# A change to a kernel

A Trainium2 kernel in raw Bass. Each change is traced through the code before it is run; then its result is given, and at the end why.

## The inputs

From the reference program:

~~~python
D_MODEL = 1024
BATCH = 1
SEQ = 256
DEPTH = 2
GRID_W = 64
CTX_LEN = 256
N_EVEN = (DEPTH + 1) // 2
N_ODD = DEPTH // 2
RMS_EPS = 1e-6
POOL_WIDTH = D_MODEL // 2
POOL_WINDOWS = (2, 4, 8, 16)
POOL_GROUP = POOL_WIDTH // len(POOL_WINDOWS)
HG_WIDTH = D_MODEL // 2
HG_HEAD_DIM = 128
HG_HEADS = HG_WIDTH // HG_HEAD_DIM
HG_CHUNK = 64
AB_IN = POOL_WIDTH + 5 * HG_WIDTH
AB_MIX = POOL_WIDTH + HG_WIDTH
ATT_HEAD_DIM = 128
ATT_HEADS = D_MODEL // ATT_HEAD_DIM
ATT_KV_HEADS = 2
ATT_GROUP = ATT_HEADS // ATT_KV_HEADS
ATT_IN = (ATT_HEADS + 2 * ATT_KV_HEADS) * ATT_HEAD_DIM
Q_BLOCK = 128
ROPE_THETA = 10000.0
FFN_HIDDEN = ((8 * D_MODEL + 3 * 256 - 1) // (3 * 256)) * 256
F32 = jnp.float32
CHUNK = 64
D_PLE = 256
N_EVEN_2 = (DEPTH + 1) // 2
N_ODD_2 = DEPTH // 2
D_FF = 2816
A_HEADS = 8
A_KV_HEADS = 2
A_GROUP = A_HEADS // A_KV_HEADS
A_HEAD_DIM = 64
A_WIDTH = A_HEADS * A_HEAD_DIM
A_KV_WIDTH = A_KV_HEADS * A_HEAD_DIM
A_WINDOW = 128
B_WIDTH = 512
B_BLOCKS = 8
def setup_inputs(seed=0):
    out = dict(first_inputs(seed))
    for name, value in second_inputs(seed + 1).items():
        if name != "x":
            out[name + "_2"] = value
    return out
def setup_inputs(seed=0):
    import zlib
    import numpy as np
    out = dict(_drawn_inputs(seed))
    spreads = {}
    factors = {'norm_g': 3.676,
     'hg_lower': 8.0,
     'hg_onorm_g': 8.0,
     'att_qnorm_g': 8.0,
     'att_knorm_g': 8.0,
     'ple_bg_2': 8.0,
     'a_sinks_2': 8.0,
     'b_conv_b_2': 4.898,
     'b_ba_2': 64.0,
     'b_bx_2': 45.448,
     'c_norm_g_2': 25.493}
    for name, (base, spread) in spreads.items():
        noise = np.random.default_rng([zlib.crc32(name.encode()), seed]).standard_normal(out[name].shape)
        drawn = base * np.exp(spread * noise) if base else spread * noise
        out[name] = jnp.asarray(drawn.astype(out[name].dtype))
    for name, factor in factors.items():
        out[name] = (out[name] * factor).astype(out[name].dtype)
    return out
~~~

## The kernel

This version passes the check below. Parts that the changes do not touch are left out, as marked.

~~~python
from contextlib import ExitStack
import numpy as np
import concourse.bass as bass
from concourse import mybir
F32 = mybir.dt.float32
U8 = mybir.dt.uint8
ALU = mybir.AluOpType
ACT = mybir.ActivationFunctionType
AX = mybir.AxisListType
P = 128
D = 1024
DT = D // P
T = 256
T2 = 2 * T
CTX, LAT, BOTH = slice(0, T), slice(T, T2), slice(0, T2)
CHUNK_COLS = 2048
SLOTS = 6
FF = 2816
FF_STEPS = FF // 256
FF_CHUNKS = 3 * FF_STEPS
RMS_EPS = 1e-6
LN_EPS = 1e-5
ALPHA2 = 2.0
ALPHA = ALPHA2 ** 0.5
HEADS = 4
LEVELS = 7
NCH = T2 // P
STAGES = [("ada0", 24), ("mix0_in", 12), ("mix0_out", 4), ("ffn0_lat", FF_CHUNKS), ("ffn0_ctx", FF_CHUNKS),
# ... lines 29 to 31 left out
START, _n = {}, 0
for _name, _count in STAGES:
    START[_name] = _n
    _n += _count
N_USES = _n
N_CHUNKS = N_USES - FF_CHUNKS
SMALL = {}
# ... lines 39 to 46 left out
SMALL_COLS = _at
G_MIX, SH_MIX, G_MIXOUT, G_FFN, SH_FFN, G_FFNOUT = range(6)
class Signals:
    def __init__(self, nc, stack, counts):
        self.nc, self.stack, self.counts = nc, stack, counts
        self.sems, self.raised, self.marks = {}, {}, {}
    def __getitem__(self, name):
        if name not in self.sems:
            self.sems[name] = self.stack.enter_context(self.nc.semaphore(name))
        return self.sems[name]
    def mark(self, name, key=None, by=1):
        self.raised[name] = self.raised.get(name, 0) + by
        self.marks[name, key] = self.raised[name]
        return by
    def at(self, name, key=None):
        return 1 if self.counts is None else self.counts[name, key]
class Order:
    def __init__(self, sem):
        self.sem, self.n = sem, 0
    def step(self):
        self.n += 1
        return 1
def bc(ap, shape):
    return ap.broadcast_to(shape)
def build(nc, stream, small, xt, consts, masks, extra, out, counts=None, stop=None, dbg=None):
    with ExitStack() as stack:
        sb = lambda name, shape, dt=F32: stack.enter_context(nc.sbuf_tensor(name, shape, dt))
        S = Signals(nc, stack, counts)
        ring = sb("ring", [P, SLOTS, CHUNK_COLS])
        X = sb("X", [P, DT, T2])
        H = sb("H", [P, DT, T2])
        SQ = sb("SQ", [P, DT, T2])
        RI = sb("RI", [P, T2])
        SM = sb("SM", [P, SMALL_COLS])
        CO = sb("CO", [P, 4 * P])
        M8 = sb("M8", [P, 2 * LEVELS * 256], U8)
        ARENA_COLS = 24832
        AR = sb("AR", [P, ARENA_COLS])
        CS = sb("CS", [P, DT, 2])
        MOD = sb("MOD", [P, 48, 2])
        GV = sb("GV", [P, 6, DT, 2])
        EPS = sb("EPS", [P, 3])
        TMP = sb("TMP", [P, 64])
        ZERO = sb("ZERO", [P, P])
        PS = stack.enter_context(nc.psum_tensor("PS", [P, 8, 512], F32))
        IDENT, ONES, ROPE, CAUSAL = (CO[:, i * P:(i + 1) * P] for i in range(4))
        sm = lambda name: SM[:, SMALL[name]]
        mod_of = lambda kind, k, s: GV[:, kind, k, s:s + 1]
        STREAM = {0: LAT, 1: CTX}
        arrived = [S[f"chunk_arrived_{i}"] for i in range(SLOTS)]
        multiplied = S["chunk_multiplied"]
        ffn_silu = S["ffn_silu"]
        ffn_gated = S["ffn_gated"]
        FFN_INDEX = {n: i for i, n in enumerate(k for k, _ in STAGES if k.startswith("ffn"))}
        def arena(at, *shape):
            n = int(np.prod(shape))
            assert at + n <= ARENA_COLS
            v = AR[:, at:at + n]
            if len(shape) == 1:
                return v
            names = "abcd"[:len(shape)]
            return v.rearrange(f"p ({' '.join(names)}) -> p {' '.join(names)}",
                               **{c: s for c, s in zip(names, shape)})
        MASKS = H.rearrange("p a b -> p (a b)")[:, 0:2 * LEVELS * 256]
        GATE = arena(22784, 2, 512)
        GATED = arena(23808, 2, 2, T)
        def need_chunk(eng, n):
            eng.wait_ge(arrived[n % SLOTS], 16 * (n // SLOTS + 1))
        def need_product(eng, n):
            eng.wait_ge(multiplied, n + 1)
        def pe_chunk_tokens_move(pe, n, x, cols, bank, width):
            need_chunk(pe, n)
            for j in range(2):
                o = PS[:, bank + j, 0:width] if width == T2 else PS[:, bank, j * T:(j + 1) * T]
                for k in range(DT):
                    ins = pe.matmul(o, ring[:, n % SLOTS, k * 256 + j * P:k * 256 + (j + 1) * P],
                                    x[:, k, cols], start=(k == 0), stop=(k == DT - 1))
            ins.then_inc(multiplied, 1)
        def pe_chunk_tokens_stay(pe, n, x, first, tiles, bank):
            need_chunk(pe, n)
            for t in range(tiles):
                for k in range(DT):
                    ins = pe.matmul(PS[:, bank + t // 2, (t % 2) * 256:(t % 2 + 1) * 256],
                                    x[:, k, first + t * P:first + (t + 1) * P],
                                    ring[:, n % SLOTS, k * 256:(k + 1) * 256],
                                    start=(k == 0), stop=(k == DT - 1))
            ins.then_inc(multiplied, 1)
        def pe_sum_features(pe, tag, src, width, bank=7):
            for k, a in enumerate(src):
                ins = pe.matmul(PS[:, bank, 0:width], ONES, a, start=(k == 0), stop=(k == len(src) - 1))
            ins.then_inc(S["feature_sums"], S.mark("feature_sums", tag))
        def pe_norm(pe, tag, cols):
            pe.wait_ge(S["squares"], S.at("squares", tag))
            pe_sum_features(pe, tag, [SQ[:, k, cols] for k in range(DT)], cols.stop - cols.start)
        def pe_ada(pe, layer):
            n0 = START[f"ada{layer}"]
            with pe.Fori(0, 24 // SLOTS) as r:
                for j in range(SLOTS):
                    pe.wait_ge(arrived[(n0 + j) % SLOTS], r * 16 + 16 * ((n0 + j) // SLOTS + 1))
                    for i in range(2):
                        for k in range(DT):
                            w = ring[:, (n0 + j) % SLOTS, k * 256 + i * P:k * 256 + (i + 1) * P]
                            ins = pe.matmul(PS[:, 6, bass.ds(r * (4 * SLOTS) + (4 * j + 2 * i), 2)], w, CS[:, k, :],
                                            start=(k == 0), stop=(k == DT - 1), skip_group_check=True)
                    ins.then_inc(multiplied, 1)
        def pe_ffn(pe, tag, x, cols):
            n0, c = START[tag], FFN_INDEX[tag]
            g0 = c * FF_STEPS
            def gate_up(d, na, more):
                for half, n in ((0, na), (1, na + 1)):
                    pe.wait_ge(arrived[n % SLOTS], more(16) + 16 * (n // SLOTS + 1))
                    for j in range(2):
                        for k in range(DT):
                            ins = pe.matmul(PS[:, 4 + 2 * d + half, j * T:(j + 1) * T],
                                            ring[:, n % SLOTS, k * 256 + j * P:k * 256 + (j + 1) * P],
                                            x[:, k, cols], start=(k == 0), stop=(k == DT - 1))
                    ins.then_inc(multiplied, 1)
            def down(d, n, last, more):
                pe.wait_ge(arrived[n % SLOTS], more(16) + 16 * (n // SLOTS + 1))
                for f in range(2):
                    for m in range(DT):
                        ins = pe.matmul(PS[:, m // 2, (m % 2) * T:(m % 2 + 1) * T],
                                        ring[:, n % SLOTS, f * D + m * P:f * D + (m + 1) * P],
                                        GATED[:, d, f, :], start=False, stop=(last and f == 1), skip_group_check=True)
                ins.then_inc(multiplied, 1)
            flat = lambda v: 0
            for b in range(4):
                pe.matmul(PS[:, b, 0:2], ZERO[:, :], ZERO[:, 0:2], start=True, stop=False, skip_group_check=True)
            gate_up(0, n0, flat)
            with pe.Fori(0, (FF_STEPS - 1) // 2) as r:
                for it in (1, 2):
                    more = lambda v: r * v
                    na = n0 + 3 * it - 1
                    gate_up(it % 2, na, more)
                    pe.wait_ge(ffn_gated, r * 2 + (g0 + it))
                    down((it - 1) % 2, na + 2, False, more)
            pe.wait_ge(ffn_gated, g0 + FF_STEPS)
            down((FF_STEPS - 1) % 2, n0 + FF_CHUNKS - 1, True, flat)
        def sp_load(sp, n, i, wait, slot):
            if wait is not None:
                sp.wait_ge(multiplied, wait)
            src = stream[bass.ds(i, 1), :, :].rearrange("o p n -> p (o n)")
            sp.dma_start(ring[:, slot, :], src).then_inc(arrived[slot], 16)
        def sp_stream(sp, first, count, shift):
            n = first
            while n < first + count and (n < SLOTS or (first + count - n) % SLOTS or n % SLOTS):
                sp_load(sp, n, n - shift, n + 1 - SLOTS if n >= SLOTS else None, n % SLOTS)
                n += 1
            rounds = (first + count - n) // SLOTS
            if rounds:
                with sp.Fori(0, rounds) as r:
                    for j in range(SLOTS):
                        sp_load(sp, n + j, r * SLOTS + (n + j - shift), r * SLOTS + (n + j + 1 - SLOTS), j)
        def act_rinv(act, order, tag, width, of, eps, bank=7):
            act.wait_ge(S["feature_sums"], S.at("feature_sums", tag))
            act.activation(RI[:, 0:width], PS[:, bank, 0:width], ACT.Ln, scale=1.0 / of, bias=EPS[:, eps:eps + 1]).then_inc(order.sem, order.step())
            act.wait_ge(order.sem, order.n)
            act.activation(RI[:, 0:width], RI[:, 0:width], ACT.Exp, scale=-0.5).then_inc(S["rinv"], S.mark("rinv", tag))
        def act_squares(act, tag, src, cols):
            act.activation(SQ[:, :, cols], src, ACT.Square).then_inc(S["squares"], S.mark("squares", tag))
        def act_ffn(act, tag):
            n0, g0 = START[tag], FFN_INDEX[tag] * FF_STEPS
            def step(d, na, more):
                act.wait_ge(multiplied, more(3) + na + 1)
                act.activation(GATE[:, d, :], PS[:, 4 + 2 * d, :], ACT.Silu).then_inc(ffn_silu, 1)
            step(0, n0, lambda v: 0)
            with act.Fori(0, (FF_STEPS - 1) // 2) as r:
                for it in (1, 2):
                    step(it % 2, n0 + 3 * it - 1, lambda v: r * (2 * v))
        def dve_ffn(dve, tag):
            n0, g0 = START[tag], FFN_INDEX[tag] * FF_STEPS
            def step(d, silu, nb, down, more):
                dve.wait_ge(ffn_silu, more(1) + silu)
                dve.wait_ge(multiplied, more(3) + nb + 1)
                if down is not None:
                    dve.wait_ge(multiplied, more(3) + down + 1)
                dve.tensor_tensor(GATED[:, d, :, :].rearrange("p a b -> p (a b)"), GATE[:, d, :],
                                  PS[:, 5 + 2 * d, :], ALU.mult).then_inc(ffn_gated, 1)
            flat = lambda v: 0
            step(0, g0 + 1, n0 + 1, None, flat)
            step(1, g0 + 2, n0 + 3, None, flat)
            with dve.Fori(0, (FF_STEPS - 3) // 2) as r:
                for it in (2, 3):
                    step(it % 2, g0 + it + 1, n0 + 3 * it, n0 + 3 * it - 2, lambda v: r * (2 * v))
            it = FF_STEPS - 1
            step(it % 2, g0 + it + 1, n0 + 3 * it, n0 + 3 * it - 2, flat)
        def rows(lo, hi):
            return bc(RI[:, lo:hi].unsqueeze(1), [P, DT, hi - lo])
        def dve_modulate(dve, order, tag, cols, g, sh, streams):
            dve.wait_ge(S["rinv"], S.at("rinv", tag))
            dve.tensor_tensor(SQ[:, :, cols], X[:, :, cols], rows(0, cols.stop - cols.start), ALU.mult).then_inc(order.sem, order.step())
            dve.wait_ge(order.sem, order.n)
            for s in streams:
                c = STREAM[s]
                for k in range(DT):
                    ins = dve.tensor_scalar(H[:, k, c], SQ[:, k, c], mod_of(g, k, s), mod_of(sh, k, s), ALU.mult, ALU.add)
                    if s != streams[-1] or k != DT - 1:
                        ins.then_inc(order.sem, order.step())
            ins.then_inc(S["normed"], S.mark("normed", tag))
        def dve_residual(dve, order, tag, y, g, s, ri=0):
            c = STREAM[s]
            dve.wait_ge(S["rinv"], S.at("rinv", tag))
            dve.tensor_tensor(SQ[:, :, c], y, rows(ri, ri + T), ALU.mult).then_inc(order.sem, order.step())
            dve.wait_ge(order.sem, order.n)
            for k in range(DT):
                ins = dve.scalar_tensor_tensor(out=X[:, k, c], in0=SQ[:, k, c], scalar=mod_of(g, k, s), in1=X[:, k, c],
                                               op0=ALU.mult, op1=ALU.add)
                if k < DT - 1:
                    ins.then_inc(order.sem, order.step())
            ins.then_inc(S["residual"], S.mark("residual", (tag, s)))
# ... lines 257 to 271 left out
        Q = arena(0, HEADS, T2)
        GS = arena(2048, HEADS, T2)
# ... lines 274 to 276 left out
        V = arena(12288, NCH, 512)
        A = arena(14336, HEADS, T2)
        U = arena(16384, HEADS, 2, T + 32)
        KT = arena(16384 + 2304, 2, 3, 512)
        ST = arena(16384 + 2304 + 3072, 2, 3, 512)
        INVC = arena(16384 + 2304, 4, T)
        SA = arena(16384 + 2304 + 1024, 2, T + 32)
        SB = arena(16384 + 2304 + 1024 + 576, 2, T + 32)
        E2 = SQ[:, :, :].rearrange("p (s a) n -> p s (a n)", s=2)
        W2 = H[:, :, :].rearrange("p (s a) n -> p s (a n)", s=2)
        STEPS = [(lv, d) for lv in range(LEVELS) for d in range(2)]
        ORD = [[0, 1, 2, 3], [1, 0, 3, 2]]
        def halves(ap, lv, which):
            return ap.rearrange("p (n two h) -> p n two h", two=2, h=1 << lv)[:, :, which, :]
# ... lines 291 to 372 left out
        def evac0(i):
            return ("taken_vector", i) if i in (8, 9, 10, 11) else ("taken_scalar", i)
# ... lines 375 to 564 left out
        AH, AKV = 8, 2
        QR = arena(0, AH, T)
        KR = arena(2048, AKV, T2)
        VV = arena(3072, NCH, AKV * P)
        RN = arena(4096, 6, T2)
        COS, SIN = arena(7168, T), arena(7424, T)
        RT = arena(7680, 2, T)
        PR = arena(8192, 2, T2)
        PT = arena(9216, 2, NCH, T)
        CAT1 = arena(11264, AH, T)
        NEGMAX, PSUM_OF, RECIP = (arena(13312 + 16 * i, 16) for i in range(3))
        UNITS = 2 * AH
        ROPE_BANKS = [6, 7, 0, 1, 2]
        QUERY_SCALE = float(P) ** -0.5
# ... lines 579 to 598 left out
            def scores(i):
                h, tt = i // 2, i % 2
                pe.wait_ge(S["rotated"], S.at("rotated", 0))
                pe.wait_ge(S["rotated"], S.at("rotated", 1 + h // 2))
                if i >= 2:
                    pe.wait_ge(S["probs"], S.at("probs", i - 2))
                pe.matmul(PS[:, 3 + i % 2, :], QR[:, h, tt * P:(tt + 1) * P], KR[:, h // 4, :], start=True, stop=True).then_inc(S["scores"], S.mark("scores", i))
            def values(i):
                h, tt = i // 2, i % 2
                pe.wait_ge(S["probs_scaled"], S.at("probs_scaled", i))
                if i >= 2:
                    pe.wait_ge(S["probs_turned"], S.at("probs_turned", i - 2))
                for st in range(NCH):
                    ins = pe.transpose(PS[:, 5 + i % 2, st * P:(st + 1) * P], PR[:, i % 2, st * P:(st + 1) * P], IDENT)
                ins.then_inc(S["turned"], S.mark("turned", i))
            def mix(h):
                pe.wait_ge(S["probs_turned"], S.at("probs_turned", 2 * h + 1))
                hp = h // 2
                if h % 2 == 0 and hp >= 2:
                    pe.wait_ge(S["heads_taken"], S.at("heads_taken", hp - 2))
                for st in range(NCH):
                    ins = pe.matmul(PS[:, (7, 0)[hp % 2], (h % 2) * T:(h % 2 + 1) * T], VV[:, st, (h // 4) * P:(h // 4 + 1) * P],
                                    PT[:, h % 2, st, :], start=(st == 0), stop=(st == NCH - 1))
                ins.then_inc(S["head_mixed"], S.mark("head_mixed", h))
# ... lines 623 to 649 left out
            def exps(i):
                act.wait_ge(S["neg_max"], S.at("neg_max", i))
                if i >= 2:
                    act.wait_ge(S["turned"], S.at("turned", i - 2))
                act.activation(PR[:, i % 2, :], PS[:, 3 + i % 2, :], ACT.Exp, bias=NEGMAX[:, i:i + 1],
                                      scale=QUERY_SCALE, accum_out=PSUM_OF[:, i:i + 1]).then_inc(S["probs"], S.mark("probs", i))
# ... lines 656 to 686 left out
            def maxima(i):
                dve.wait_ge(S["scores"], S.at("scores", i))
                dve.tensor_reduce(NEGMAX[:, i:i + 1], PS[:, 3 + i % 2, :], AX.X, ALU.max).then_inc(order.sem, order.step())
                dve.wait_ge(order.sem, order.n)
                dve.tensor_scalar(NEGMAX[:, i:i + 1], NEGMAX[:, i:i + 1], -QUERY_SCALE, None, ALU.mult).then_inc(S["neg_max"], S.mark("neg_max", i))
# ... lines 692 to 702 left out
        def take_heads(dve, hp):
            dve.wait_ge(S["head_mixed"], S.at("head_mixed", 2 * hp + 1))
            dve.tensor_copy(CAT1[:, 2 * hp:2 * hp + 2, :].rearrange("p a b -> p (a b)"), PS[:, (7, 0)[hp % 2], :]).then_inc(S["heads_taken"], S.mark("heads_taken", hp))
        ACC = PS[:, 0:4, :].rearrange("p b (m t) -> p (b m) t", t=T)
        XL = X[:, :, LAT]
        def pe_layernorm(pe, tag):
            pe.wait_ge(S["summed"], S.at("summed", tag))
            pe_sum_features(pe, (tag, "mean"), [X[:, k, LAT] for k in range(DT)], T)
            pe.wait_ge(S["centred"], S.at("centred", tag))
            pe_norm(pe, tag, LAT)
        def act_layernorm(act, order, tag):
            act.wait_ge(S["centred"], S.at("centred", tag))
            act_squares(act, tag, XL, LAT)
            act_rinv(act, order, tag, T, D, 1)
        def dve_layernorm(dve, order, tag, coef, g):
            dve.scalar_tensor_tensor(out=XL, in0=ACC, scalar=coef / ALPHA, in1=XL, op0=ALU.mult, op1=ALU.add).then_inc(S["summed"], S.mark("summed", tag))
            dve.wait_ge(S["feature_sums"], S.at("feature_sums", (tag, "mean")))
            mean = bc(PS[:, 7, 0:T].unsqueeze(1), [P, DT, T])
            dve.wait_ge(S["summed"], S.at("summed", tag))
            dve.scalar_tensor_tensor(out=XL, in0=mean, scalar=-1.0 / D, in1=XL, op0=ALU.mult, op1=ALU.add).then_inc(S["centred"], S.mark("centred", tag))
            dve.wait_ge(S["rinv"], S.at("rinv", tag))
            dve.tensor_tensor(SQ[:, :, LAT], XL, rows(0, T), ALU.mult).then_inc(order.sem, order.step())
            dve.wait_ge(order.sem, order.n)
            for k in range(DT):
                ins = dve.tensor_scalar(X[:, k, LAT], SQ[:, k, LAT], sm("ln_g")[:, g * 8 + k:g * 8 + k + 1],
                                        sm("ln_b")[:, g * 8 + k:g * 8 + k + 1], ALU.mult, ALU.add)
                if k < DT - 1:
                    ins.then_inc(order.sem, order.step())
            ins.then_inc(S["ln_out"], S.mark("ln_out", tag))
            dve.wait_ge(S["ln_out"], S.at("ln_out", tag))
        PEMB = arena(20736, 2, 2, T)
        def pe_ple(pe, l):
            n0 = START[f"ple{l}"]
            for i in range(4):
                pe_chunk_tokens_move(pe, n0 + i, X, LAT, i, T)
            need_chunk(pe, n0 + 4)
            pe.wait_ge(S["emb_loaded"], S.at("emb_loaded", l))
            for m in range(DT):
                for k in range(2):
                    ins = pe.matmul(PS[:, 4 + m // 2, (m % 2) * T:(m % 2 + 1) * T],
                                    ring[:, (n0 + 4) % SLOTS, k * D + m * P:k * D + (m + 1) * P], PEMB[:, l - 2, k, :],
                                    start=(k == 0), stop=(k == 1))
            ins.then_inc(multiplied, 1)
        def act_ple(act, order, l):
            for m in range(DT):
                need_product(act, START[f"ple{l}"] + m // 2)
                b = (l - 2) * 8 + m
                act.activation(SQ[:, m, LAT], ACC[:, m, :], ACT.Sigmoid, bias=sm("ple_bg")[:, b:b + 1]).then_inc(S["ple_gate"], S.mark("ple_gate", (l, m)))
        def dve_ple(dve, order, l):
            need_product(dve, START[f"ple{l}"] + 4)
            dve.wait_ge(S["ple_gate"], S.at("ple_gate", (l, DT - 1)))
            dve.tensor_tensor(SQ[:, :, LAT], SQ[:, :, LAT], PS[:, 4:8, :].rearrange("p b (m t) -> p (b m) t", t=T), ALU.mult).then_inc(order.sem, order.step())
            dve.wait_ge(order.sem, order.n)
            dve.tensor_tensor(XL, XL, SQ[:, :, LAT], ALU.add).then_inc(S["ple_out"], S.mark("ple_out", l))
            dve.wait_ge(S["ple_out"], S.at("ple_out", l))
        WH, KEYS = 8, 384
        KV = arena(0, 512)
        QW = arena(512, 4, T)
        BXR = arena(1536, 4, T)
        BX = arena(2560, 4, T)
        BG = arena(3584, 4, T)
        BIAS = arena(4608, WH, KEYS)
        SC = arena(7680, WH, KEYS)
        PTW = arena(10752, WH, KEYS)
        CAT2 = arena(13824, DT, T)
        GR, GI = arena(15872, 4, T), arena(16896, 4, T)
        LA, TH = arena(17920, 4, T), arena(18944, 4, T)
        WAX = H[:, 0:2, :].rearrange("p a (i n) -> p (a i) n", i=4)
        MW, NMW, ESW, SUMW, DENW = (arena(19968 + 16 * i, WH, 2) for i in range(5))
        SPL = arena(20048, 4, 4)
        flat = lambda ap: ap.rearrange("p a b -> p (a b)")
        def blocks(ap):
            return ap[:, :, 0:P], ap[:, :, P:KEYS]
        SCORE_BANKS = [7, 0, 1, 2]
# ... lines 777 to 946 left out
        QKV = arena(0, 24, T)
        QD, KD3, VD = QKV[:, 0:8, :], QKV[:, 8:16, :], QKV[:, 16:24, :]
        ZS = arena(6144, DH, T)
        RN3 = arena(8192, 8, T2)
        XI, XT = arena(8192, 4, T2), arena(10240, 4, T2)
        QG, KBG = arena(12288, DH, T), arena(14336, DH, T)
        DM = arena(16384, DH, T)
        LT = arena(18432, DH, T)
        AT = arena(20480, DH, T)
        ROWS = arena(22528, 2, T)
        GROW, BROW = ROWS[0:DH, 0, :], ROWS[0:DH, 1, :]
        W8 = arena(23040, 4, T)
        COLS = arena(24064, 2, 3, DH)
        NA = TMP[0:DH, 0:2]
        ZT, CT = SQ[:, 0:4, :], SQ[:, 4:8, :]
        VB, KDEC = (H[:, 4 * i:4 * i + 4, :].rearrange("p a (b n) -> p (a b) n", b=4) for i in range(2))
        OD = arena(0, DH, T)
        ST3 = arena(16384, DH * P)
        RV = arena(18432, 2, DH * P)
        NEGL = X[:, 0:4, CTX]
        def unit(i):
            return i // 4, slice((i % 4) * P, (i % 4 + 1) * P)
# ... lines 969 to 1223 left out
            def mask(lv, g):
                if lv:
                    dve.wait_ge(S["product"], S.at("product", (lv - 1, g)))
                m = bc(NEGL[:, lv // 2, (lv % 2) * P:(lv % 2 + 1) * P].unsqueeze(1), [P, 4, P])
                dve.tensor_tensor(by4(CT[:, g, :]), by4(lt4[:, g, :]), m, ALU.mult).then_inc(S["masked_l"], S.mark("masked_l", (lv, g)))
# ... lines 1229 to 1263 left out
        PARTS = ["mix0", "layer0", "mix1", "layer1", "preffn2", "mix2", "layer2", "preffn3", "mix3", "layer3"]
        AFTER = {"mix0": "mix0_out", "layer0": "ffn0_ctx", "mix1": "mix1_out", "layer1": "ffn1_lat", "preffn2": "ffn2",
                 "mix2": "mix2_out", "layer2": "ple2", "preffn3": "ffn4", "mix3": "mix3_out", "layer3": "ple3"}
        LASTUSE = START[AFTER[stop or "layer3"]] + dict(STAGES)[AFTER[stop or "layer3"]]
        go = lambda part: stop is None or PARTS.index(part) <= PARTS.index(stop)
        def dve_rest(dve, order):
# ... lines 1270 to 1274 left out
            dve_residual(dve, order, "mix1_post", ACC, G_MIXOUT, 0)
            dve.wait_ge(S["residual"], S.at("residual", ("mix1_post", 0)))
            if not go("layer1"):
                return
            dve_modulate(dve, order, "ffn1_pre", LAT, G_FFN, SH_FFN, (0,))
            dve_ffn(dve, "ffn1_lat")
            dve_residual(dve, order, "ffn1_lat", ACC, G_FFNOUT, 0)
            dve.wait_ge(S["residual"], S.at("residual", ("ffn1_lat", 0)))
            for l in (2, 3):
                if not go(f"preffn{l}"):
                    return
                dve_ffn(dve, f"ffn{2 * l - 2}")
# ... lines 1287 to 1295 left out
                dve_ffn(dve, f"ffn{2 * l - 1}")
# ... lines 1297 to 1317 left out
        def _(pe):
# ... lines 1319 to 1328 left out
            pe.wait_ge(S["normed"], S.at("normed", "ffn0_pre"))
            pe_ffn(pe, "ffn0_lat", H, LAT)
            pe_norm(pe, "ffn0_lat", LAT)
            pe.wait_ge(S["residual"], S.at("residual", ("ffn0_lat", 0)))
            pe_ffn(pe, "ffn0_ctx", H, CTX)
            pe_norm(pe, "ffn0_ctx", CTX)
            if not go("mix1"):
                return
            pe.wait_ge(S["residual"], S.at("residual", ("ffn0_ctx", 1)))
            pe_ada(pe, 1)
            pe_norm(pe, "mix1", BOTH)
# ... lines 1340 to 1344 left out
            pe.wait_ge(S["normed"], S.at("normed", "ffn1_pre"))
            pe_ffn(pe, "ffn1_lat", H, LAT)
# ... lines 1347 to 1349 left out
            pe.wait_ge(S["residual"], S.at("residual", ("ffn1_lat", 0)))
            pe_ffn(pe, "ffn2", X, LAT)
            pe_layernorm(pe, "ffn2")
            if not go("mix2"):
                return
            pe.wait_ge(S["ln_out"], S.at("ln_out", "ffn2"))
            pe_mix2(pe)
            pe_layernorm(pe, "mix2")
            if not go("layer2"):
                return
            pe.wait_ge(S["ln_out"], S.at("ln_out", "mix2"))
            pe_ffn(pe, "ffn3", X, LAT)
            pe_layernorm(pe, "ffn3")
            pe.wait_ge(S["ln_out"], S.at("ln_out", "ffn3"))
            pe_ple(pe, 2)
            if not go("preffn3"):
                return
            pe.wait_ge(S["ple_out"], S.at("ple_out", 2))
            pe_ffn(pe, "ffn4", X, LAT)
            pe_layernorm(pe, "ffn4")
            if not go("mix3"):
                return
            pe.wait_ge(S["ln_out"], S.at("ln_out", "ffn4"))
            pe_mix3(pe)
            pe_layernorm(pe, "mix3")
            if not go("layer3"):
                return
            pe.wait_ge(S["ln_out"], S.at("ln_out", "mix3"))
            pe_ffn(pe, "ffn5", X, LAT)
            pe_layernorm(pe, "ffn5")
            pe.wait_ge(S["ln_out"], S.at("ln_out", "ffn5"))
            pe_ple(pe, 3)
        @block.scalar
        def _(act):
            order = Order(S["scalar_order"])
            act.wait_ge(S["small_loaded"], S.at("small_loaded"))
            act.activation(CS[:, :, :], sm("cvec").rearrange("p (k s) -> p k s", s=2), ACT.Silu).then_inc(S["cond_silu"], S.mark("cond_silu"))
            act.wait_ge(S["lower_max"], S.at("lower_max"))
            act.activation(TMP[:, 32:48], TMP[:, 32:48], ACT.Exp).then_inc(S["lower_exp"], S.mark("lower_exp"))
# ... lines 1389 to 1395 left out
            if stop == "mix0":
                return
            act.wait_ge(S["residual"], S.at("residual", ("mix0_post", 1)))
            act_squares(act, "ffn0_pre", X[:, :, :], BOTH)
            act_rinv(act, order, "ffn0_pre", T2, D, 0)
            for s, tag in ((0, "ffn0_lat"), (1, "ffn0_ctx")):
                act_ffn(act, tag)
# ... lines 1403 to 1405 left out
            if not go("mix1"):
                return
            act.wait_ge(S["residual"], S.at("residual", ("ffn0_ctx", 1)))
            act_squares(act, "mix1", X[:, :, :], BOTH)
            act_rinv(act, order, "mix1", T2, D, 0)
# ... lines 1411 to 1414 left out
            if not go("layer1"):
                return
            act.wait_ge(S["residual"], S.at("residual", ("mix1_post", 0)))
            act_squares(act, "ffn1_pre", XL, LAT)
            act_rinv(act, order, "ffn1_pre", T, D, 0)
            act_ffn(act, "ffn1_lat")
# ... lines 1421 to 1423 left out
            for l in (2, 3):
                if not go(f"preffn{l}"):
                    return
                act_ffn(act, f"ffn{2 * l - 2}")
# ... lines 1428 to 1434 left out
                act_ffn(act, f"ffn{2 * l - 1}")
# ... lines 1436 to 1438 left out
        def _(dve):
# ... lines 1440 to 1444 left out
            lo = sm("lower").rearrange("p (r n) -> p r n", r=2)
            dve.tensor_tensor(TMP[:, 48:56], lo[:, 0, :], lo[:, 1, :], ALU.max).then_inc(order.sem, order.step())
            dve.wait_ge(order.sem, order.n)
            dve.tensor_tensor(TMP[:, 32:40], lo[:, 0, :], TMP[:, 48:56], ALU.subtract).then_inc(order.sem, order.step())
            dve.tensor_tensor(TMP[:, 40:48], lo[:, 1, :], TMP[:, 48:56], ALU.subtract).then_inc(S["lower_max"], S.mark("lower_max"))
            dve.wait_ge(S["lower_exp"], S.at("lower_exp"))
# ... lines 1451 to 1465 left out
            if stop == "mix0":
                dve.wait_ge(S["residual"], S.at("residual", ("mix0_post", 1)))
                dve.memset(TMP[:, 62:63], 0.0).then_inc(S["finished"], S.mark("finished"))
                return
            dve_modulate(dve, order, "ffn0_pre", BOTH, G_FFN, SH_FFN, (0, 1))
            for s, tag in ((0, "ffn0_lat"), (1, "ffn0_ctx")):
                dve_ffn(dve, tag)
                dve_residual(dve, order, tag, ACC, G_FFNOUT, s)
            dve.wait_ge(S["residual"], S.at("residual", ("ffn0_ctx", 1)))
            dve_rest(dve, order)
            dve.memset(TMP[:, 62:63], 0.0).then_inc(S["finished"], S.mark("finished"))
        @block.gpsimd
        def _(pool):
            order = Order(S["pool_order"])
            pool_mix0(pool, order)
            if not go("mix1"):
                return
            pool.wait_ge(S["residual"], S.at("residual", ("mix0_post", 1)))
            pool.dma_start(AR[:, 7168:7680], extra["rope"]).then_inc(S["rope_loaded"], S.mark("rope_loaded", by=16))
            pemb = PEMB.rearrange("p l k t -> p (l k t)")
            pool.dma_start(pemb, extra["pt"]).then_inc(S["emb_loaded"], S.mark("emb_loaded", 2, by=16))
# ... lines 1487 to 1499 left out
def tiles(a):
    a = np.asarray(a)
    a = a.reshape(*a.shape[:-1], a.shape[-1] // P, P)
    return np.ascontiguousarray(np.moveaxis(a, -1, 0))
def chunks_in(w):
    k, n = w.shape
    return w.reshape(k // P, P, n // 256, 256).transpose(2, 1, 0, 3).reshape(n // 256, P, -1)
def chunks_out(w):
    return w.reshape(w.shape[0] // 256, 2, P, D).transpose(0, 2, 1, 3).reshape(-1, P, 2 * D)
def chunks_ffn(wg, wu, wd):
    g, u, d = chunks_in(wg), chunks_in(wu), chunks_out(wd)
    order = [g[0], u[0]]
    for i in range(1, FF_STEPS):
        order += [g[i], u[i], d[i - 1]]
    return np.stack(order + [d[FF_STEPS - 1]])
def shape_constants():
# ... lines 1516 to 1527 left out
    for lv in range(LEVELS):
        h = 1 << lv
        for d in range(2):
# ... lines 1531 to 1533 left out
            masks[:, 2 * lv + d] = np.tile((same & in_k).astype(np.float32), (1, NCH))
# ... lines 1535 to 1540 left out
    ang = np.concatenate([np.tile(pos[a][None, :] * freq[:, None], (2, 1)) for a in range(2)], 0)
    ropes = np.concatenate([np.cos(ang), np.sin(ang)], 1).astype(np.float32)
    bias = np.zeros((P, 8, 384), np.float32)
    for half, (at, keys) in enumerate(((0, P), (P, T))):
# ... lines 1545 to 1615 left out
def program(nc, arrays, out_shape, counts=None, stop=None):
    aps = {n: nc.dram_tensor(n, a.shape, mybir.dt.from_np(a.dtype), kind="ExternalInput").ap() for n, a in arrays.items()}
    out = nc.dram_tensor("out", out_shape, F32, kind="ExternalOutput").ap()
    extra = {n: aps[n] for n in aps if n not in ("stream", "small", "xt", "consts", "masks")}
    marks = build(nc, aps["stream"], aps["small"], aps["xt"], aps["consts"], aps["masks"], extra, out, counts, stop)
    return marks
def kernel(**inputs):
    import concourse.bacc as _bacc
    from concourse.bass_utils import run_bass_kernel_spmd as _run
    arrays = lay_out(inputs)
    shape = (P, DT, T)
    counts = program(_bacc.Bacc("TRN2", target_bir_lowering=False, num_devices=1), arrays, shape)
    nc = _bacc.Bacc("TRN2", target_bir_lowering=False, num_devices=1)
    program(nc, arrays, shape, counts)
    r = _run(nc, [arrays], core_ids=[0])
    y = r.results[0]["out"]
    return np.ascontiguousarray(y.transpose(2, 1, 0)).reshape(1, T, D)
~~~

## The check

Each version is built for the chip and then run in the instruction-level simulator with its race detector on. The run must end, and the outputs must be finite and agree with the reference within bounds. A version can fail by a data race, a semaphore race, a deadlock, NaN or inf, wrong values, a read of memory that it has not written, or a refusal by the build. The simulator fills memory that was never written with NaN and refuses most reads of bytes that still belong to an earlier tile.

## Change 1, to the kernel above

~~~diff
--- before.py
+++ after.py
@@ -3,6 +3,7 @@
 import concourse.bass as bass
 from concourse import mybir
 F32 = mybir.dt.float32
+F32R = mybir.dt.float32r
 U8 = mybir.dt.uint8
 ALU = mybir.AluOpType
 ACT = mybir.ActivationFunctionType
@@ -72,7 +73,14 @@
     with ExitStack() as stack:
         sb = lambda name, shape, dt=F32: stack.enter_context(nc.sbuf_tensor(name, shape, dt))
         S = Signals(nc, stack, counts)
+        ARENA_COLS = 24832
+        def same_place(name, shape):
+            with nc.sbuf_tensor(name, shape, F32R) as rounded:
+                return rounded
+        RING_R = same_place("ring_r", [P, SLOTS, CHUNK_COLS])
         ring = sb("ring", [P, SLOTS, CHUNK_COLS])
+        AR_R = same_place("AR_r", [P, ARENA_COLS])
+        AR = sb("AR", [P, ARENA_COLS])
         X = sb("X", [P, DT, T2])
         H = sb("H", [P, DT, T2])
         SQ = sb("SQ", [P, DT, T2])
@@ -80,8 +88,6 @@
         SM = sb("SM", [P, SMALL_COLS])
         CO = sb("CO", [P, 4 * P])
         M8 = sb("M8", [P, 2 * LEVELS * 256], U8)
-        ARENA_COLS = 24832
-        AR = sb("AR", [P, ARENA_COLS])
         CS = sb("CS", [P, DT, 2])
         MOD = sb("MOD", [P, 48, 2])
         GV = sb("GV", [P, 6, DT, 2])
@@ -96,12 +102,15 @@
         arrived = [S[f"chunk_arrived_{i}"] for i in range(SLOTS)]
         multiplied = S["chunk_multiplied"]
         ffn_silu = S["ffn_silu"]
+        ffn_hidden = S["ffn_hidden"]
         ffn_gated = S["ffn_gated"]
+        split_hi = S["split_hi"]
+        split_lo = S["split_lo"]
         FFN_INDEX = {n: i for i, n in enumerate(k for k, _ in STAGES if k.startswith("ffn"))}
-        def arena(at, *shape):
+        def arena(at, *shape, of=AR):
             n = int(np.prod(shape))
             assert at + n <= ARENA_COLS
-            v = AR[:, at:at + n]
+            v = of[:, at:at + n]
             if len(shape) == 1:
                 return v
             names = "abcd"[:len(shape)]
@@ -109,7 +118,10 @@
                                **{c: s for c, s in zip(names, shape)})
         MASKS = H.rearrange("p a b -> p (a b)")[:, 0:2 * LEVELS * 256]
         GATE = arena(22784, 2, 512)
-        GATED = arena(23808, 2, 2, T)
+        HIDDEN = arena(23808, 2, 2 * T)
+        W_HI = arena(8192, 3, CHUNK_COLS, of=AR_R)
+        X_HI, X_LO = (arena(14336 + 2048 * i, DT, T, of=AR_R) for i in range(2))
+        G_HI, G_LO = (arena(18432 + 1024 * i, 2, 2, T, of=AR_R) for i in range(2))
         def need_chunk(eng, n):
             eng.wait_ge(arrived[n % SLOTS], 16 * (n // SLOTS + 1))
         def need_product(eng, n):
@@ -149,39 +161,48 @@
                             ins = pe.matmul(PS[:, 6, bass.ds(r * (4 * SLOTS) + (4 * j + 2 * i), 2)], w, CS[:, k, :],
                                             start=(k == 0), stop=(k == DT - 1), skip_group_check=True)
                     ins.then_inc(multiplied, 1)
-        def pe_ffn(pe, tag, x, cols):
+        def pe_ffn(pe, tag):
             n0, c = START[tag], FFN_INDEX[tag]
-            g0 = c * FF_STEPS
-            def gate_up(d, na, more):
-                for half, n in ((0, na), (1, na + 1)):
-                    pe.wait_ge(arrived[n % SLOTS], more(16) + 16 * (n // SLOTS + 1))
+            g0, s0 = c * FF_STEPS, c * FF_CHUNKS
+            def need_split(r, i):
+                pe.wait_ge(split_lo, r + (s0 + i + 1))
+            def gate_up(d, i, r):
+                for half in range(2):
+                    n = n0 + i + half
+                    need_split(r, i + half)
                     for j in range(2):
+                        o = PS[:, 4 + 2 * d + half, j * T:(j + 1) * T]
                         for k in range(DT):
-                            ins = pe.matmul(PS[:, 4 + 2 * d + half, j * T:(j + 1) * T],
-                                            ring[:, n % SLOTS, k * 256 + j * P:k * 256 + (j + 1) * P],
-                                            x[:, k, cols], start=(k == 0), stop=(k == DT - 1))
+                            if i + half + j == 0 and k % 4 == 0:
+                                pe.wait_ge(S["x_lo"], S.at("x_lo", (tag, k // 4)))
+                            w = slice(k * 256 + j * P, k * 256 + (j + 1) * P)
+                            w_hi, w_lo = W_HI[:, (i + half) % 3, w], RING_R[:, n % SLOTS, w]
+                            pe.matmul(o, w_hi, X_HI[:, k, :], start=(k == 0), stop=False)
+                            pe.matmul(o, w_hi, X_LO[:, k, :], start=False, stop=False)
+                            ins = pe.matmul(o, w_lo, X_HI[:, k, :], start=False, stop=(k == DT - 1))
                     ins.then_inc(multiplied, 1)
-            def down(d, n, last, more):
-                pe.wait_ge(arrived[n % SLOTS], more(16) + 16 * (n // SLOTS + 1))
+            def down(d, i, last, r):
+                n = n0 + i
+                need_split(r, i)
                 for f in range(2):
                     for m in range(DT):
-                        ins = pe.matmul(PS[:, m // 2, (m % 2) * T:(m % 2 + 1) * T],
-                                        ring[:, n % SLOTS, f * D + m * P:f * D + (m + 1) * P],
-                                        GATED[:, d, f, :], start=False, stop=(last and f == 1), skip_group_check=True)
+                        o = PS[:, m // 2, (m % 2) * T:(m % 2 + 1) * T]
+                        w = slice(f * D + m * P, f * D + (m + 1) * P)
+                        w_hi, w_lo = W_HI[:, i % 3, w], RING_R[:, n % SLOTS, w]
+                        pe.matmul(o, w_hi, G_HI[:, d, f, :], start=False, stop=False, skip_group_check=True)
+                        pe.matmul(o, w_hi, G_LO[:, d, f, :], start=False, stop=False, skip_group_check=True)
+                        ins = pe.matmul(o, w_lo, G_HI[:, d, f, :], start=False, stop=(last and f == 1), skip_group_check=True)
                 ins.then_inc(multiplied, 1)
-            flat = lambda v: 0
             for b in range(4):
                 pe.matmul(PS[:, b, 0:2], ZERO[:, :], ZERO[:, 0:2], start=True, stop=False, skip_group_check=True)
-            gate_up(0, n0, flat)
+            gate_up(0, 0, 0)
             with pe.Fori(0, (FF_STEPS - 1) // 2) as r:
                 for it in (1, 2):
-                    more = lambda v: r * v
-                    na = n0 + 3 * it - 1
-                    gate_up(it % 2, na, more)
+                    gate_up(it % 2, 3 * it - 1, r * 6)
                     pe.wait_ge(ffn_gated, r * 2 + (g0 + it))
-                    down((it - 1) % 2, na + 2, False, more)
+                    down((it - 1) % 2, 3 * it + 1, False, r * 6)
             pe.wait_ge(ffn_gated, g0 + FF_STEPS)
-            down((FF_STEPS - 1) % 2, n0 + FF_CHUNKS - 1, True, flat)
+            down((FF_STEPS - 1) % 2, FF_CHUNKS - 1, True, 0)
         def sp_load(sp, n, i, wait, slot):
             if wait is not None:
                 sp.wait_ge(multiplied, wait)
@@ -204,32 +225,74 @@
             act.activation(RI[:, 0:width], RI[:, 0:width], ACT.Exp, scale=-0.5).then_inc(S["rinv"], S.mark("rinv", tag))
         def act_squares(act, tag, src, cols):
             act.activation(SQ[:, :, cols], src, ACT.Square).then_inc(S["squares"], S.mark("squares", tag))
+        def act_split_chunk(act, tag, i, r=0, turns=0):
+            n = START[tag] + i
+            act.wait_ge(arrived[n % SLOTS], turns * 16 + 16 * (n // SLOTS + 1))
+            act.wait_ge(multiplied, r + (START[tag] + max(i - 2, 0)))
+            act.activation(W_HI[:, i % 3, :], ring[:, n % SLOTS, :], ACT.Identity).then_inc(split_hi, 1)
+        def dve_split_chunk(dve, tag, i, r=0):
+            n = START[tag] + i
+            dve.wait_ge(split_hi, r + (FFN_INDEX[tag] * FF_CHUNKS + i + 1))
+            dve.tensor_tensor(RING_R[:, n % SLOTS, :], ring[:, n % SLOTS, :], W_HI[:, i % 3, :], ALU.subtract).then_inc(split_lo, 1)
+        def act_split_first(act, tag):
+            for i in range(3):
+                act_split_chunk(act, tag, i)
+        def dve_split_first(dve, tag):
+            for i in range(3):
+                dve_split_chunk(dve, tag, i)
+        def act_split_input(act, tag, x):
+            act.wait_ge(multiplied, START[tag])
+            for h in range(2):
+                act.activation(X_HI[:, 4 * h:4 * h + 4, :], x[:, 4 * h:4 * h + 4, :], ACT.Identity).then_inc(S["x_hi"], S.mark("x_hi", (tag, h)))
+        def dve_split_input(dve, tag, x):
+            for h in range(2):
+                dve.wait_ge(S["x_hi"], S.at("x_hi", (tag, h)))
+                dve.tensor_tensor(X_LO[:, 4 * h:4 * h + 4, :], x[:, 4 * h:4 * h + 4, :], X_HI[:, 4 * h:4 * h + 4, :],
+                                  ALU.subtract).then_inc(S["x_lo"], S.mark("x_lo", (tag, h)))
         def act_ffn(act, tag):
-            n0, g0 = START[tag], FFN_INDEX[tag] * FF_STEPS
-            def step(d, na, more):
-                act.wait_ge(multiplied, more(3) + na + 1)
-                act.activation(GATE[:, d, :], PS[:, 4 + 2 * d, :], ACT.Silu).then_inc(ffn_silu, 1)
-            step(0, n0, lambda v: 0)
-            with act.Fori(0, (FF_STEPS - 1) // 2) as r:
+            n0 = START[tag]
+            def silu(it, r=0):
+                act.wait_ge(multiplied, r + (n0 + max(3 * it - 1, 0) + 1))
+                act.activation(GATE[:, it % 2, :], PS[:, 4 + 2 * (it % 2), :], ACT.Silu).then_inc(ffn_silu, 1)
+            def splits(it, r=0, turns=0):
+                for i in range(3 * it + (2 if it else 3), min(3 * it + 5, FF_CHUNKS)):
+                    act_split_chunk(act, tag, i, r, turns)
+            silu(0)
+            splits(0)
+            with act.Fori(0, (FF_STEPS - 3) // 2) as r:
                 for it in (1, 2):
-                    step(it % 2, n0 + 3 * it - 1, lambda v: r * (2 * v))
+                    silu(it, r * 6)
+                    splits(it, r * 6, r)
+            for it in (FF_STEPS - 2, FF_STEPS - 1):
+                silu(it)
+                splits(it)
         def dve_ffn(dve, tag):
             n0, g0 = START[tag], FFN_INDEX[tag] * FF_STEPS
-            def step(d, silu, nb, down, more):
-                dve.wait_ge(ffn_silu, more(1) + silu)
-                dve.wait_ge(multiplied, more(3) + nb + 1)
-                if down is not None:
-                    dve.wait_ge(multiplied, more(3) + down + 1)
-                dve.tensor_tensor(GATED[:, d, :, :].rearrange("p a b -> p (a b)"), GATE[:, d, :],
-                                  PS[:, 5 + 2 * d, :], ALU.mult).then_inc(ffn_gated, 1)
-            flat = lambda v: 0
-            step(0, g0 + 1, n0 + 1, None, flat)
-            step(1, g0 + 2, n0 + 3, None, flat)
+            def gating(it, steps=0, r=0):
+                d = it % 2
+                dve.wait_ge(ffn_silu, steps + (g0 + it + 1))
+                dve.wait_ge(multiplied, r + (n0 + (3 * it if it else 1) + 1))
+                if it >= 2:
+                    dve.wait_ge(multiplied, r + (n0 + 3 * it - 1))
+                gate, up = GATE[:, d, :], PS[:, 5 + 2 * d, :]
+                both = lambda ap: ap[:, d, :, :].rearrange("p a b -> p (a b)")
+                dve.tensor_tensor(both(G_HI), gate, up, ALU.mult).then_inc(ffn_hidden, 1)
+                dve.tensor_tensor(HIDDEN[:, d, :], gate, up, ALU.mult).then_inc(ffn_hidden, 1)
+                dve.wait_ge(ffn_hidden, steps * 2 + 2 * (g0 + it + 1))
+                dve.tensor_tensor(both(G_LO), HIDDEN[:, d, :], both(G_HI), ALU.subtract).then_inc(ffn_gated, 1)
+            gating(0)
+            for i in (3, 4):
+                dve_split_chunk(dve, tag, i)
+            def step(it, steps=0, r=0):
+                dve_split_chunk(dve, tag, 3 * it + 2, r)
+                gating(it, steps, r)
+                for i in range(3 * it + 3, min(3 * it + 5, FF_CHUNKS)):
+                    dve_split_chunk(dve, tag, i, r)
+            step(1)
             with dve.Fori(0, (FF_STEPS - 3) // 2) as r:
                 for it in (2, 3):
-                    step(it % 2, g0 + it + 1, n0 + 3 * it, n0 + 3 * it - 2, lambda v: r * (2 * v))
-            it = FF_STEPS - 1
-            step(it % 2, g0 + it + 1, n0 + 3 * it, n0 + 3 * it - 2, flat)
+                    step(it, r * 2, r * 6)
+            step(FF_STEPS - 1)
         def rows(lo, hi):
             return bc(RI[:, lo:hi].unsqueeze(1), [P, DT, hi - lo])
         def dve_modulate(dve, order, tag, cols, g, sh, streams):
@@ -1277,12 +1340,16 @@
             if not go("layer1"):
                 return
             dve_modulate(dve, order, "ffn1_pre", LAT, G_FFN, SH_FFN, (0,))
+            dve_split_first(dve, "ffn1_lat")
+            dve_split_input(dve, "ffn1_lat", H[:, :, LAT])
             dve_ffn(dve, "ffn1_lat")
             dve_residual(dve, order, "ffn1_lat", ACC, G_FFNOUT, 0)
             dve.wait_ge(S["residual"], S.at("residual", ("ffn1_lat", 0)))
             for l in (2, 3):
                 if not go(f"preffn{l}"):
                     return
+                dve_split_first(dve, f"ffn{2 * l - 2}")
+                dve_split_input(dve, f"ffn{2 * l - 2}", XL)
                 dve_ffn(dve, f"ffn{2 * l - 2}")
                 need_product(dve, START[f"ffn{2 * l - 2}"] + FF_CHUNKS - 1)
                 dve_layernorm(dve, order, f"ffn{2 * l - 2}", 0.5, 3 * (l - 2))
@@ -1293,6 +1360,8 @@
                 dve_layernorm(dve, order, f"mix{l}", 1.0, 3 * (l - 2) + 1)
                 if not go(f"layer{l}"):
                     return
+                dve_split_first(dve, f"ffn{2 * l - 1}")
+                dve_split_input(dve, f"ffn{2 * l - 1}", XL)
                 dve_ffn(dve, f"ffn{2 * l - 1}")
                 need_product(dve, START[f"ffn{2 * l - 1}"] + FF_CHUNKS - 1)
                 dve_layernorm(dve, order, f"ffn{2 * l - 1}", 0.5, 3 * (l - 2) + 2)
@@ -1326,11 +1395,10 @@
             if stop == "mix0":
                 return
             pe_norm(pe, "ffn0_pre", BOTH)
-            pe.wait_ge(S["normed"], S.at("normed", "ffn0_pre"))
-            pe_ffn(pe, "ffn0_lat", H, LAT)
+            pe_ffn(pe, "ffn0_lat")
             pe_norm(pe, "ffn0_lat", LAT)
             pe.wait_ge(S["residual"], S.at("residual", ("ffn0_lat", 0)))
-            pe_ffn(pe, "ffn0_ctx", H, CTX)
+            pe_ffn(pe, "ffn0_ctx")
             pe_norm(pe, "ffn0_ctx", CTX)
             if not go("mix1"):
                 return
@@ -1342,13 +1410,11 @@
             if not go("layer1"):
                 return
             pe_norm(pe, "ffn1_pre", LAT)
-            pe.wait_ge(S["normed"], S.at("normed", "ffn1_pre"))
-            pe_ffn(pe, "ffn1_lat", H, LAT)
+            pe_ffn(pe, "ffn1_lat")
             pe_norm(pe, "ffn1_lat", LAT)
             if not go("preffn2"):
                 return
-            pe.wait_ge(S["residual"], S.at("residual", ("ffn1_lat", 0)))
-            pe_ffn(pe, "ffn2", X, LAT)
+            pe_ffn(pe, "ffn2")
             pe_layernorm(pe, "ffn2")
             if not go("mix2"):
                 return
@@ -1357,15 +1423,13 @@
             pe_layernorm(pe, "mix2")
             if not go("layer2"):
                 return
-            pe.wait_ge(S["ln_out"], S.at("ln_out", "mix2"))
-            pe_ffn(pe, "ffn3", X, LAT)
+            pe_ffn(pe, "ffn3")
             pe_layernorm(pe, "ffn3")
             pe.wait_ge(S["ln_out"], S.at("ln_out", "ffn3"))
             pe_ple(pe, 2)
             if not go("preffn3"):
                 return
-            pe.wait_ge(S["ple_out"], S.at("ple_out", 2))
-            pe_ffn(pe, "ffn4", X, LAT)
+            pe_ffn(pe, "ffn4")
             pe_layernorm(pe, "ffn4")
             if not go("mix3"):
                 return
@@ -1374,8 +1438,7 @@
             pe_layernorm(pe, "mix3")
             if not go("layer3"):
                 return
-            pe.wait_ge(S["ln_out"], S.at("ln_out", "mix3"))
-            pe_ffn(pe, "ffn5", X, LAT)
+            pe_ffn(pe, "ffn5")
             pe_layernorm(pe, "ffn5")
             pe.wait_ge(S["ln_out"], S.at("ln_out", "ffn5"))
             pe_ple(pe, 3)
@@ -1399,6 +1462,9 @@
             act_squares(act, "ffn0_pre", X[:, :, :], BOTH)
             act_rinv(act, order, "ffn0_pre", T2, D, 0)
             for s, tag in ((0, "ffn0_lat"), (1, "ffn0_ctx")):
+                act_split_first(act, tag)
+                act.wait_ge(S["normed"], S.at("normed", "ffn0_pre"))
+                act_split_input(act, tag, H[:, :, STREAM[s]])
                 act_ffn(act, tag)
                 need_product(act, START[tag] + FF_CHUNKS - 1)
                 act_squares(act, tag, ACC, STREAM[s])
@@ -1417,6 +1483,9 @@
             act.wait_ge(S["residual"], S.at("residual", ("mix1_post", 0)))
             act_squares(act, "ffn1_pre", XL, LAT)
             act_rinv(act, order, "ffn1_pre", T, D, 0)
+            act_split_first(act, "ffn1_lat")
+            act.wait_ge(S["normed"], S.at("normed", "ffn1_pre"))
+            act_split_input(act, "ffn1_lat", H[:, :, LAT])
             act_ffn(act, "ffn1_lat")
             need_product(act, START["ffn1_lat"] + FF_CHUNKS - 1)
             act_squares(act, "ffn1_lat", ACC, LAT)
@@ -1424,6 +1493,12 @@
             for l in (2, 3):
                 if not go(f"preffn{l}"):
                     return
+                act_split_first(act, f"ffn{2 * l - 2}")
+                if l == 2:
+                    act.wait_ge(S["residual"], S.at("residual", ("ffn1_lat", 0)))
+                else:
+                    act.wait_ge(S["ple_out"], S.at("ple_out", 2))
+                act_split_input(act, f"ffn{2 * l - 2}", XL)
                 act_ffn(act, f"ffn{2 * l - 2}")
                 act_layernorm(act, order, f"ffn{2 * l - 2}")
                 if not go(f"mix{l}"):
@@ -1432,6 +1507,9 @@
                 act_layernorm(act, order, f"mix{l}")
                 if not go(f"layer{l}"):
                     return
+                act_split_first(act, f"ffn{2 * l - 1}")
+                act.wait_ge(S["ln_out"], S.at("ln_out", f"mix{l}"))
+                act_split_input(act, f"ffn{2 * l - 1}", XL)
                 act_ffn(act, f"ffn{2 * l - 1}")
                 act_layernorm(act, order, f"ffn{2 * l - 1}")
                 act_ple(act, order, l)
@@ -1469,6 +1547,8 @@
                 return
             dve_modulate(dve, order, "ffn0_pre", BOTH, G_FFN, SH_FFN, (0, 1))
             for s, tag in ((0, "ffn0_lat"), (1, "ffn0_ctx")):
+                dve_split_first(dve, tag)
+                dve_split_input(dve, tag, H[:, :, STREAM[s]])
                 dve_ffn(dve, tag)
                 dve_residual(dve, order, tag, ACC, G_FFNOUT, s)
             dve.wait_ge(S["residual"], S.at("residual", ("ffn0_ctx", 1)))
~~~

### Trace

1. Hunks in order.
- `F32R` is added. `same_place` allocates `ring_r` and `AR_r`, leaves their context, and `ring` and `AR` follow. `AR` moves up.
- New semaphores are `ffn_hidden`, `split_hi` and `split_lo`. `arena` gains `of`.
- New arena views, in columns: W_HI 8192-14335, X_HI 14336-16383, X_LO 16384-18431, G_HI 18432-19455, G_LO 19456-20479. HIDDEN replaces GATED at 23808-24831.
- `pe_ffn` loses `x, cols`. It waits on `split_lo` and `x_lo`, and each product becomes three matmuls.
- Split helpers are added for ScalarE and VectorE. `act_ffn` and `dve_ffn` are rewritten around them.
- Callers on VectorE and ScalarE add the splits.
- PE callers lose waits: `normed` (ffn0_lat, ffn1_lat), `residual` (ffn2), `ln_out` mix2 (ffn3), `ple_out` (ffn4), `ln_out` mix3 (ffn5). ffn0_ctx keeps its `residual` wait.

2. Aliases. Is SBUF grown, or are the names in different places? `with nc.sbuf_tensor(...) as rounded: return rounded` frees the space at once, and `ring` with the same byte size is allocated directly after, so the addresses coincide and the total is unchanged. The same holds for AR. Both fp32r operands of every new matmul are written under the fp32r names by ScalarE (`W_HI`, `X_HI`) or VectorE (`RING_R`, `X_LO`, `G_HI`, `G_LO`). The Trainium skill does not say more on rounding producers; the operands are SBUF reads with outputs of 256 columns in one bank, which is legal.

3. Arena views against each other and PEMB. G_LO ends at 20480, PEMB is 20736-21759, GATE starts at 22784. None overlap. CAT1 (11264-13311) and CAT2 (13824-15871) overlap the new views; are they still being read? `act.wait_ge(multiplied, START[tag] + max(i-2, 0))` demands every earlier chunk, the output projections among them, and `act_split_input` has `wait_ge(multiplied, START[tag])`. Prefetches in the left-out pool lines cannot be judged.

4. Split counts, first trip. ScalarE does chunks 0, 1, 2, then the input, `silu(0)` (multiplied n0+1), then 3 (n0+1) and 4 (n0+2). VectorE splits 0-2, the input, then `gating(0)` (multiplied n0+2), 3, 4. PE runs chunks 0, 1, then `gate_up(1, 2)` on 2, 3, then `ffn_gated` g0+1, then down chunk 4. ScalarE `silu(1)` waits n0+3, chunks 5, 6, 7 wait n0+3, n0+4, n0+5. VectorE splits 5, gates 1 (n0+4), then 6, 7. No cycle appears.

5. Middle and last trips. FF_STEPS is 11. The ScalarE loop makes 4 trips over it = 1..8; 9 does 29-31, and 10 does `range(32, min(35, 33))`, chunk 32. VectorE loops 2..9, then `step(10)` splits 32 and gates. In trip r both sides add 6, so `i % 3` and `n % SLOTS` stay constant and `arrived` grows by 16. Total splits are 33 per FFN, matching `s0 = c * FF_CHUNKS`. Counts close.

6. Reuse. W_HI slot i%3 was last read by chunk i-3, whose product brings multiplied to START+i-2, the awaited number. G_HI[d] was read by down(it-2), chunk 3it-2, giving n0+3it-1, the awaited number. GATE[d] and banks 4+2d, 5+2d: PE passes `ffn_gated` g0+it-1 before down(it-2), which precedes gate_up(it), so gating(it-2) is finished. The in-place ring write is followed by matmul and then `multiplied` before SP reloads. HIDDEN is read after `ffn_hidden`, so the same-engine hazard is covered.

7. Do the removed PE waits leave anything bare? What `x_lo` replaces is the ordering of the x operand: x_lo follows x_hi, which follows `normed`, `residual`, `ple_out` or `ln_out` on ScalarE. But `pe_ffn` starts, before any wait, with `for b in range(4): pe.matmul(PS[:, b, 0:2], ZERO[:, :], ZERO[:, 0:2], start=True, ...)`. Only after that comes `gate_up(0, 0, 0)` and its `need_split`. So banks 0-3 need their readers finished by what PE has already waited on.

8. ffn0_lat: PE passed `pe_norm(pe, "ffn0_pre", BOTH)`, whose squares ScalarE issues after `residual` ("mix0_post", 1). ACC is free. ffn0_ctx keeps its wait. ffn1_lat: squares of ffn1_pre follow `residual` ("mix1_post", 0). These close.

9. ffn3 and ffn5: `pe_layernorm` waits `S["summed"]`, incremented by the instruction that reads `in0=ACC`, so banks 0-3 are free.

10. ffn2: PE order is `pe_ffn(pe, "ffn1_lat")`, `pe_norm(pe, "ffn1_lat", LAT)`, `pe_ffn(pe, "ffn2")`. `pe_norm` waits only for `squares`, which covers ScalarE's read of ACC. VectorE then runs `dve_residual(dve, order, "ffn1_lat", ACC, G_FFNOUT, 0)`: it waits `rinv`, which ScalarE raises after PE's `feature_sums`, and reads banks 0-3 in `tensor_tensor(SQ[:, :, c], y, ...)`. PE's zero matmuls follow the feature sums at once, with no wait on that read. The deleted line `pe.wait_ge(S["residual"], S.at("residual", ("ffn1_lat", 0)))` was the order. PE writes columns 0:2 of banks 0-3, VectorE reads the same words, and nothing orders the two.

11. Could anything else order it? TensorE's queue keeps its own order, but VectorE's read sits behind two ScalarE activations, and PE waits for neither. On the likely schedule the zeros land first and the residual reads zeros in those columns. The PSUM page of the Trainium skill also makes a TensorE write beside a VectorE access of one bank and quadrant a collision if they overlap in time.

12. ffn4: `pe_ple(pe, 2)` fills banks 0-3, and `act_ple` reads `ACC[:, m, :]` under `need_product`. PE next issues the zero matmuls of ffn4 with the `ple_out` wait gone. ScalarE's sigmoid reads are unordered with them: the same fault again.

13. Forecast. Split counters, buffers and aliases hold. The first fault met is at ffn2, where the zeroing of banks 0-3 races with the residual's read of ACC; it exists on every schedule and the race detector should report it before values are compared. The same fault at ffn4 comes later. The forecast is a data race.

Verdict before the run: it fails with a data race (chance of passing: 4 in 100).

### Result

The version failed with a data race.

~~~text
PsumBankConflict: PSUM bank conflict (core 0): DVE READ(PS) and the earlier PE WRITE(PS) both use PSUM bank 0, partitions 0-31, and nothing orders them: the earlier instruction is PE instruction #6528 and engine DVE is only synchronized with PE instructions through #6527.
Prior Instruction I-3771 :  PE Matmult out=[dt.float32@PS_set:[[4096, 128], [1, 2]]] in=[dt.float32@ZERO_set:[[128, 128], [1, 2]], dt.float32@ZERO_set:[[128, 128], [1, 128]]] start_tensor_calc=True stop_tensor_calc=False tile_size=(128, 128) tile_position=(0, 0) 
Current Instruction I-9451 : DVE TensorTensor wait:S[rinv]>=9 out=[dt.float32@SQ_set+256:[[4096, 128], [512, 8], [1, 256]]] in=[dt.float32@PS_set:[[4096, 128], [1, 2048]], dt.float32@RI_set:[[512, 128], [0, 8], [1, 256]]] op=AluOpType.mult  update:S[vector_order]++1
~~~

## Trying a fix

Step 10 found this fault: PE #6528 (I-3771) is the zero matmul on bank 0, and DVE I-9451 is the `ffn1_lat` residual read, waiting only for `rinv` 9. DVE knows PE through #6527. Step 12 names the same slip at `ffn4`; restoring both PE waits supplies the order.

~~~diff
--- before.py
+++ after.py
@@ -1415,4 +1415,5 @@
             if not go("preffn2"):
                 return
+            pe.wait_ge(S["residual"], S.at("residual", ("ffn1_lat", 0)))
             pe_ffn(pe, "ffn2")
             pe_layernorm(pe, "ffn2")
@@ -1430,4 +1431,5 @@
             if not go("preffn3"):
                 return
+            pe.wait_ge(S["ple_out"], S.at("ple_out", 2))
             pe_ffn(pe, "ffn4")
             pe_layernorm(pe, "ffn4")
~~~

Both waits now precede the zero matmuls, after the last readers of banks 0-3. Neither adds a cycle: `residual` needs feature sums already issued, and `ple_out` needs products already issued. Banks 4-7 remain guarded by `x_lo`. No count or allocation changes. The remaining risk is a later fault hidden by this one, likely in left-out arena users or the final numerical comparison; the printed counters and reuse orders close. Chance of passing: 89 in 100.

The patched version passed the check.

The pass confirms that the reported conflict is gone with the two waits restored; the patched version was not run on a chip. At `ffn2` the `residual` wait is the cure, though it also waits for VectorE's eight updates of `X` that follow the read of `ACC`. At `ffn4`, where no run reported or tested the gap alone, `ple_out` also waits for VectorE's last add, which is more than the sigmoid reads of banks 0-3 need. The patch gives up a zeroing beside the VectorE instructions that follow the last reads of banks 0-3; the split products and the other removed waits stay as changed.

## Why change 1 failed

The deciding rule, from the conflict check and the PSUM page of the Trainium skill, is that accesses by two engines to one bank and quadrant must be ordered, whichever words they touch. Before the change, PE's `residual` and `ple_out` waits stood ahead of the whole of `pe_ffn`, so they guarded the zeroing as well as the input operand.

A chip would be harmed too (not run): zeros may land before the read and spoil columns 0:2 of each bank, or overlap it, which the PSUM page says raises `PSUM_COLLISION`.

The trace in hindsight. Step 10 decided it, and step 7 had found the unguarded loop that makes it possible. The numbers in steps 4 to 6 hold on a recount. Step 12's second fault is a real gap by the printed code, though no run reported it; the patched version closes it with PE's `ple_out` wait. That version keeps the aliases, split counters and reuse waits, so the doubts of steps 2 to 6 are settled for the simulator. Step 3 left the pool prefetches open because their lines are not printed. Step 1's list of new semaphores is incomplete: `x_hi` and `x_lo` are new too, and step 7 uses them rightly.

To carry over. When a wait on the consumer engine is dropped because a later wait covers the input operand, check every earlier instruction of that block, such as a PSUM-zeroing matmul, for buffers whose last readers or writers only the dropped wait had ordered.
